# A change to a kernel

A Trainium2 kernel in Tile. Each change is traced through the code before it is run; then its result is given, and at the end why.

## The inputs

From the reference program:

~~~python
D_MODEL = 1024
BATCH = 1
SEQ = 1024
DEPTH = 1
GDN_HEADS = 8
GDN_DK = 128
GDN_DV = 128
GDN_CONV = 4
GDN_CHUNK = 64
MLA_HEADS = 8
MLA_Q_RANK = 384
MLA_KV_RANK = 256
MLA_NOPE = 128
MLA_ROPE = 64
MLA_V = 128
ROPE_THETA = 10000.0
Q_BLOCK = 128
D_FF = 2816
FFN_CONV = 3
EPS = 1e-6
SPLIT_SIZES = (
    3 * GDN_HEADS * GDN_DK if GDN_DK == GDN_DV else 2 * GDN_HEADS * GDN_DK + GDN_HEADS * GDN_DV,
    GDN_HEADS * GDN_DV,
    GDN_HEADS,
    GDN_HEADS,
    MLA_Q_RANK,
    MLA_KV_RANK,
    MLA_ROPE,
    D_MODEL,
    D_MODEL,
)
D_IN = sum(SPLIT_SIZES)
kernel_name = "hybrid_gdn_mla_convffn_block"
_drawn_inputs = setup_inputs
def setup_inputs(seed: int = 0) -> dict:
    key = jax.random.key(seed)
    ks = jax.random.split(key, 24)
    L, D = DEPTH, D_MODEL
    nrm = lambda k, shape, fan: jax.random.normal(k, shape, jnp.float32) * (fan ** -0.5)
    gain = lambda k, n: 1.0 + 0.05 * jax.random.normal(k, (L, n), jnp.float32)
    a_log = jnp.log(jax.random.uniform(ks[3], (L, GDN_HEADS), jnp.float32, 1.0, 16.0))
    dt = jnp.exp(jax.random.uniform(ks[4], (L, GDN_HEADS), jnp.float32, math.log(1e-3), math.log(1e-1)))
    dt_bias = dt + jnp.log(-jnp.expm1(-dt))
    return {
        "x": jax.random.normal(ks[0], (BATCH, SEQ, D), jnp.float32),
        "norm_mix_g": gain(ks[1], D),
        "w_in": nrm(ks[2], (L, D, D_IN), D),
        "conv_qkv_w": nrm(ks[5], (L, GDN_CONV, SPLIT_SIZES[0]), GDN_CONV),
        "gdn_a_log": a_log,
        "gdn_dt_bias": dt_bias,
        "gdn_norm_g": gain(ks[6], GDN_DV),
        "mla_q_norm_g": gain(ks[7], MLA_Q_RANK),
        "w_uq": nrm(ks[8], (L, MLA_Q_RANK, MLA_HEADS * (MLA_NOPE + MLA_ROPE)), MLA_Q_RANK),
        "mla_kv_norm_g": gain(ks[9], MLA_KV_RANK),
        "w_ukv": nrm(ks[10], (L, MLA_KV_RANK, MLA_HEADS * (MLA_NOPE + MLA_V)), MLA_KV_RANK),
        "w_o_gdn": nrm(ks[11], (L, GDN_HEADS * GDN_DV, D), GDN_HEADS * GDN_DV),
        "w_o_mla": nrm(ks[12], (L, MLA_HEADS * MLA_V, D), MLA_HEADS * MLA_V),
        "w_out": nrm(ks[13], (L, D, D), D),
        "norm_ffn_g": gain(ks[14], D),
        "w_up": nrm(ks[15], (L, D, 2 * D_FF), D),
        "conv_ffn_w": nrm(ks[16], (L, FFN_CONV, 2 * D_FF), FFN_CONV),
        "w_down": nrm(ks[17], (L, D_FF, D), D_FF),
        "norm_final_g": 1.0 + 0.05 * jax.random.normal(ks[18], (D,), jnp.float32),
    }
def setup_inputs(seed=0):
    import zlib
    import numpy as np
    out = dict(_drawn_inputs(seed))
    spreads = {}
    factors = {'gdn_norm_g': 14.728, 'mla_q_norm_g': 8.0, 'mla_kv_norm_g': 8.0, 'norm_ffn_g': 5.809}
    for name, (base, spread) in spreads.items():
        noise = np.random.default_rng([zlib.crc32(name.encode()), seed]).standard_normal(out[name].shape)
        drawn = base * np.exp(spread * noise) if base else spread * noise
        out[name] = __import__('jax').numpy.asarray(drawn.astype(out[name].dtype))
    for name, factor in factors.items():
        out[name] = (out[name] * factor).astype(out[name].dtype)
    return out
~~~

## The kernel

This version passes the check below. Parts that the changes do not touch are left out, as marked.

~~~python
from contextlib import ExitStack
import numpy as np
import concourse.bass as bass
import concourse.tile as tile
from concourse import mybir
F32 = mybir.dt.float32
F32R = mybir.dt.float32r
BF16 = mybir.dt.bfloat16
AF = mybir.ActivationFunctionType
ALU = mybir.AluOpType
AX = mybir.AxisListType
PSUM = bass.MemoryType.PSUM
DRAM = bass.MemoryType.DRAM
P = 128
S = 1024
D = 1024
NS = S // P
KD = D // P
H = 8
QR, KVR, ROPE = 384, 256, 64
DFF = 2816
NF = DFF // P
EPS = 1e-6
SCALE = float(128 + ROPE) ** -0.5
BIG = 1e30
OFF_GATE = 3072
OFF_TOK = 4096
N_TOK0 = 400
N_TOK1 = 320
N_TOK = N_TOK0 + N_TOK1
OFF_GA = 4816
OFF_GB = 5840
N_C = QR + KVR + ROPE
BLK = 16
NB = P // BLK
# ... lines 36 to 58 left out
def f(ap):
    return ap.bitcast(F32)
class Block:
    def __init__(self, ctx, tc, ins, out, dbg=None):
        self.ctx, self.tc, self.nc = ctx, tc, tc.nc
        self.i, self.out, self.dbg = ins, out, dbg
        self.const = self.pool(ctx, "const")
        self.dram = ctx.enter_context(tc.tile_pool(name="dram", bufs=1, space=DRAM))
        self.load_constants()
    def dump(self, name, ap):
        if self.dbg is not None and name in self.dbg:
            self.nc.sync.dma_start(out=self.dbg[name], in_=ap)
    def load_constants(self):
        nc, const = self.nc, self.const
        mats = const.tile([P, 7, P], F32, name="mats")
        nc.scalar.dma_start(out=mats[:, 0, :], in_=self.i["c_mats"][:, 0, :])
        self.ident, self.tri, self.strict, self.ones = (mats[:, n, :] for n in range(4))
        self.blk, self.lvl = mats[:, 4, :], {BLK: mats[:, 5, :], 2 * BLK: mats[:, 6, :]}
        self.mats = mats
        pw = const.tile([P, 2, NS], F32, name="pw")
        nc.vector.memset(pw[:, 0, :], -0.5)
        nc.vector.memset(pw[:, 1, :], 0.5)
        self.mhalf, self.phalf = pw[:, 0, :], pw[:, 1, :]
    def load_small(self, stage):
# ... lines 83 to 85 left out
        neg = stage.tile([P, 2, P], F32, name="neg")
        nc.sync.dma_start(out=neg, in_=i["c_mats"][:, 7:9, :])
        bfm = const.tile([P, 3, P], BF16, name="bfm")
        nc.vector.tensor_copy(out=bfm[:, 0, :], in_=self.ident)
        nc.vector.tensor_copy(out=bfm[:, 1:3, :], in_=neg)
        self.identb, self.negq, self.negt = (bfm[:, n, :] for n in range(3))
        eye = const.tile([NS * NB, BLK, BLK], F32, name="eye")
        nc.gpsimd.memset(eye, 0.0)
# ... lines 94 to 96 left out
        rows = stage.tile([P, 3, P], F32, name="rows")
        nc.vector.memset(rows, 0.0)
        nc.sync.dma_start(out=rows[0:96, 0, :], in_=i["conv_qkv_w"][0].rearrange("j (n p) -> (j n) p", p=P))
        for r, name in ((96, "mla_q_norm_g"), (99, "mla_kv_norm_g"), (101, "gdn_norm_g")):
            n = i[name].shape[1] // P
            nc.sync.dma_start(out=rows[r:r + n, 0, :], in_=i[name][0].rearrange("(n p) -> n p", p=P))
        cf = i["conv_ffn_w"][0].rearrange("j (n p) -> (j n) p", p=P)
        nc.sync.dma_start(out=rows[:, 1, :], in_=cf[0:P])
        nc.sync.dma_start(out=rows[0:3 * 2 * NF - P, 2, :], in_=cf[P:])
        cols = const.tile([P, 3, P], F32, name="cols")
        ps = self.bank("sc", (P, 4, P))
        for n in range(3):
            nc.tensor.transpose(ps[:, n, :], rows[:, n, :], self.ident)
        nc.scalar.copy(out=cols, in_=ps[:, 0:3, :])
        self.cw = cols[:, 0, 0:96].rearrange("p (j n) -> p n j", j=4)
        self.g_c, self.g_gdn = cols[:, 0, 96:101], cols[:, 0, 101:102]
        self.cf = cols[:, 1:3, :].rearrange("p a b -> p (a b)")[:, :3 * 2 * NF].rearrange("p (j n) -> p n j", j=3)
        ad = const.tile([P, 2, H], F32, name="ad")
        nc.sync.dma_start(out=ad[:, 0, :], in_=i["gdn_a_log"].partition_broadcast(P))
        nc.sync.dma_start(out=ad[:, 1, :], in_=i["gdn_dt_bias"].partition_broadcast(P))
        self.a_log, self.dt_bias = ad[:, 0, :], ad[:, 1, :]
    def pool(self, c, name, bufs=1, **kw):
        return c.enter_context(self.tc.tile_pool(name=name, bufs=bufs, reuse_waits="tile", **kw))
    def phase(self, c, wname, width, wbufs, **banks):
        self.wp, self.ww, self.wb = self.pool(c, wname), width, wbufs
        self.ps = self.pool(c, wname + "_ps", space=PSUM)
        self.banks = banks
    def wtile(self, name, kt, n, dt=F32R):
        t = self.wp.tile([P, self.ww], dt, name=name, bufs=self.wb[{"raw": 0}.get(name, 1)])
        return t[:, :kt * n].rearrange("p (k n) -> p k n", k=kt)
    def bank(self, tag, shape=(P, 512)):
        return self.ps.tile(list(shape), F32, name=tag, bufs=self.banks[tag])
    def load_rope(self, pool):
        rope = pool.tile([P, 2, NS, ROPE], F32, name="rope")
        self.nc.sync.dma_start(out=rope, in_=self.i["c_rope"])
        self.rope_c, self.rope_s = rope[:, 0], rope[:, 1]
    def load_w(self, src, kt, n, keep=None, tag="w"):
        nc = self.nc
        raw = self.wtile("raw", kt, n, F32)
        nc.sync.dma_start(out=raw, in_=src)
        if keep is None:
            hi, lo = self.wtile(tag + "hi", kt, n), self.wtile(tag + "lo", kt, n)
        else:
            hi, lo = keep
        nc.scalar.copy(out=hi, in_=raw)
        nc.vector.tensor_tensor(out=lo, in0=raw, in1=f(hi), op=ALU.subtract)
        return hi, lo
    def rows(self, w):
        return w.rearrange("(k p) n -> p k n", p=P)
    def rstd(self, pool, ss, n, name):
        nc = self.nc
        m = ss.shape[-1]
        ms = pool.tile([P, m], F32, name=name + "_ms")
        nc.vector.tensor_scalar(out=ms, in0=ss, scalar1=1.0 / n, scalar2=EPS, op0=ALU.mult, op1=ALU.add)
        r = pool.tile([P, m], F32, name=name + "_r")
        nc.gpsimd.tensor_tensor(out=r, in0=ms, in1=self.mhalf[:, :m], op=ALU.pow)
        return r
    def mm3(self, ps, l, r, first, last):
        nc = self.nc
        (lh, ll), (rh, rl) = l, r
        nc.tensor.matmul(ps, lhsT=ll, rhs=rh, start=first, stop=False)
        nc.tensor.matmul(ps, lhsT=lh, rhs=rh, start=False, stop=False)
        nc.tensor.matmul(ps, lhsT=lh, rhs=rl, start=False, stop=last)
    def proj(self, ps, w, rhs, kt):
        nc = self.nc
        (wh, wl), (rh, rl) = w, rhs
        for k in range(kt):
            for n in range(2):
                c = slice(n * 512, (n + 1) * 512)
                nc.tensor.matmul(ps[:, n, :], lhsT=wl[:, k, :], rhs=rh[:, k, c], start=k == 0, stop=False)
            for n in range(2):
                c = slice(n * 512, (n + 1) * 512)
                nc.tensor.matmul(ps[:, n, :], lhsT=wh[:, k, :], rhs=rh[:, k, c], start=False, stop=False)
                nc.tensor.matmul(ps[:, n, :], lhsT=wh[:, k, :], rhs=rl[:, k, c], start=False, stop=k == kt - 1)
    def norm_transpose(self, xt, gb, pool, hT, s, tag):
        nc = self.nc
        h = pool.tile([P, D], F32, name="h")
        ss = pool.tile([P, 1], F32, name="ss")
        nc.scalar.activation(out=h, in_=xt, func=AF.Square, accum_out=ss)
        r = self.rstd(pool, ss, D, "rs")
        nc.vector.scalar_tensor_tensor(out=h, in0=xt, scalar=r, in1=gb, op0=ALU.mult, op1=ALU.mult)
        for half in range(2):
            ps = self.bank(tag, (P, 4, P))
            for k in range(4):
                kk = half * 4 + k
                nc.tensor.transpose(ps[:, k, :], h[:, kk * P:(kk + 1) * P], self.ident)
            hi = hT[0][:, half * 4:half * 4 + 4, s * P:(s + 1) * P]
            lo = hT[1][:, half * 4:half * 4 + 4, s * P:(s + 1) * P]
            nc.scalar.copy(out=hi, in_=ps)
            nc.vector.tensor_tensor(out=lo, in0=ps, in1=f(hi), op=ALU.subtract)
    def mix_in(self, hT):
        nc, tc, i = self.nc, self.tc, self.i
        with ExitStack() as c:
            p1 = self.pool(c, "p1", 2)
            p1c = self.pool(c, "p1c", 1)
            gb = p1c.tile([P, D], F32, name="gmix")
            whi = p1c.tile([P, KD, N_TOK], F32R, name="wt_hi")
            wlo = p1c.tile([P, KD, N_TOK], F32R, name="wt_lo")
            ab = p1c.tile([P, NS, 2 * H], F32, name="ab")
            cT = p1c.tile([P, 6, S], F32, name="cT")
            for s in range(NS):
                xt = p1.tile([P, D], F32, name="xt")
# ... lines 199 to 208 left out
            for s in range(NS):
# ... lines 210 to 219 left out
                cn = p1.tile([P, N_C], F32, name="cn")
                ss = p1.tile([P, 2], F32, name="ssc")
# ... lines 222 to 230 left out
                t2 = p1.tile([P, ROPE], F32, name="t2")
# ... lines 232 to 248 left out
    def decays(self, pool, ab):
# ... lines 250 to 252 left out
        t = lambda name: pool.tile(sh, F32, name=name)
# ... lines 254 to 256 left out
        xa, e, q, s2, acc = t("sp_x"), t("sp_e"), t("sp_q"), t("sp_s2"), t("sp_acc")
# ... lines 258 to 262 left out
        nc.vector.reciprocal(out=q, in_=q)
        nc.vector.tensor_tensor(out=q, in0=q, in1=e, op=ALU.mult)
        nc.vector.tensor_tensor(out=s2, in0=q, in1=q, op=ALU.mult)
        terms = list(range(19, 0, -2))
# ... lines 267 to 273 left out
        na = pool.tile([P, H], F32, name="na")
        nc.scalar.activation(out=na, in_=self.a_log, func=AF.Exp)
        nc.vector.tensor_scalar(out=na, in0=na, scalar1=-1.0, scalar2=None, op0=ALU.mult)
        mk = lambda name: const.tile(sh, F32, name=name)
# ... lines 278 to 286 left out
    def gdn_conv(self, g, hT, col, out=None):
        nc = self.nc
        w = self.load_w(self.rows(self.i["w_in"][0][:, col:col + P]), KD, P)
        ps = self.bank("mm", (P, 2, 512))
        self.proj(ps, w, hT, KD)
        src = ps.rearrange("p a b -> p (a b)")
        acc = g.tile([P, S], F32, name="acc", bufs=3)
# ... lines 294 to 301 left out
    def gdn_gate(self, g, hT, h):
        gate = g.tile([P, S], F32, name="gate")
        w = self.load_w(self.rows(self.i["w_in"][0][:, OFF_GATE + h * P:OFF_GATE + (h + 1) * P]), KD, P)
        ps = self.bank("mm", (P, 2, 512))
        self.proj(ps, w, hT, KD)
        self.nc.scalar.activation(out=gate, in_=ps.rearrange("p a b -> p (a b)"), func=AF.Silu)
        return gate
    def gdn_prepare(self, g, h, kq, vt):
        nc = self.nc
        sm = lambda: self.bank("pp", (P, 4, P))
        bcc = lambda ap: ap.unsqueeze(1).to_broadcast([P, NS, P])
        ktok = g.tile([P, NS, P], F32, name="ktok", bufs=2)
        vhat = g.tile([P, NS, P], F32, name="vhat", bufs=2)
        junk = g.tile([P, P], BF16, name="junkp")
        st = lambda name, w=NS: g.tile([P, w], F32, name=name, bufs=2)
        ssk, nk, nrm, cj, cje, ssq = st("ssk"), st("nk"), st("nrm"), st("cj"), st("cje"), st("ssq")
# ... lines 318 to 326 left out
        nc.vector.reciprocal(out=cj, in_=nk)
# ... lines 328 to 336 left out
        sqq = g.tile([P, S], F32, name="bt", bufs=2)
        nc.gpsimd.tensor_tensor(out=sqq.rearrange("p (c i) -> p c i", i=P), in0=kq[:, :, 1, :], in1=kq[:, :, 1, :], op=ALU.mult)
        ps = self.bank("pp")
# ... lines 340 to 342 left out
        lg = g.tile([P, NS, P], F32, name="bt", bufs=2)
        nc.gpsimd.tensor_tensor(out=lg, in0=bcc(self.strict), in1=self.glog[:, h, :].unsqueeze(2).to_broadcast([P, NS, P]), op=ALU.mult)
        dt = g.tile([P, NS, P], F32, name="dt")
# ... lines 346 to 351 left out
        ma = g.tile([P, NS, 2, P], F32, name="ma", bufs=2)
# ... lines 353 to 357 left out
        return dict(ktok=ktok, vhat=vhat, ma=ma, cje=cje, ssq=ssq, xc=self.gdn_blocks(g, h, ma[:, :, 0, :]))
    def gdn_blocks(self, g, h, mt):
# ... lines 360 to 363 left out
        mb = g.tile([NS * NB, BLK, BLK], F32, name="mb")
        nc.gpsimd.dma_start(out=mb, in_=bass.AP(md.tensor, md.offset, [[plane // NB, NS * NB], [P, BLK], [1, BLK]]))
        xb = g.tile([NS * NB, BLK, BLK], F32, name="xb")
        nc.vector.tensor_copy(out=xb, in_=self.eye_blk)
        tmp = g.tile([NS * NB, BLK, BLK], F32, name="xtmp")
# ... lines 369 to 375 left out
        xc = g.tile([P, NS, BLK], F32, name="xc", bufs=2)
        nc.gpsimd.dma_start(out=xc, in_=bass.AP(xd.tensor, xd.offset, [[BLK, P], [NB * BLK * BLK, NS], [1, BLK]]))
        return xc
    def gdn_inverse(self, g, ma, xc):
        nc = self.nc
        bank = lambda: self.bank("pp", (P, 4, P))
# ... lines 382 to 384 left out
        xx = g.tile([P, NS, P], F32, name="xx")
# ... lines 386 to 388 left out
        xt = g.tile([P, NS, P], F32, name="xt", bufs=2)
        for cs, cc in halves:
# ... lines 391 to 394 left out
        tt = g.tile([P, NS, P], F32, name="tt")
        hp = P // 2
        for b in (BLK, 2 * BLK):
            bt = g.tile([P, NS, P], F32, name="bt", bufs=2)
# ... lines 399 to 413 left out
        for cs, cc in halves:
# ... lines 415 to 423 left out
    def gdn_scan(self, g, h, kq, pre, xt):
        nc = self.nc
        ktok, vhat, ma, cje = (pre[n] for n in ("ktok", "vhat", "ma", "cje"))
        bank = lambda: self.bank("sc")
        small = lambda name, b=2: g.tile([P, P], F32, name=name, bufs=b)
        o = g.tile([P, NS, P], F32, name="o")
        sso = g.tile([P, NS], F32, name="sso", bufs=2)
        state = None
        for c in range(NS):
# ... lines 433 to 467 left out
            junk = g.tile([P, P], BF16, name="junk")
            nc.scalar.activation(out=junk, in_=o[:, c, :], func=AF.Square, accum_out=sso[:, c:c + 1])
        return o, sso
    def gdn_finish(self, g, h, o, sso, ssq, gate):
        nc = self.nc
        ro = g.tile([P, NS], F32, name="ro", bufs=2)
# ... lines 474 to 484 left out
    def gdn(self, hT):
        with ExitStack() as c:
            g = self.pool(c, "gdn")
            kq, vt, pre, xt = {}, {}, {}, {}
            def keys(h):
                kq[h] = g.tile([P, NS, 2, P], F32, name="kq", bufs=2)
                self.gdn_conv(g, hT, 1024 + h * P, kq[h][:, :, 0, :])
                self.gdn_conv(g, hT, h * P, kq[h][:, :, 1, :])
            def values(h):
                vt[h] = self.gdn_conv(g, hT, 2048 + h * P)
            def prepare(h):
                pre[h] = self.gdn_prepare(g, h, kq[h], vt.pop(h))
            def inverse(h):
                xt[h] = self.gdn_inverse(g, pre[h]["ma"], pre[h]["xc"])
# ... lines 499 to 505 left out
            for h in range(H):
                o, sso = self.gdn_scan(g, h, kq.pop(h), pre[h], xt.pop(h))
                gate = self.gdn_gate(g, hT, h)
                if h + 2 < H:
                    values(h + 2)
                self.branch_gate(g, hT, 2 * h)
                self.gdn_finish(g, h, o, sso, pre.pop(h)["ssq"], gate)
# ... lines 513 to 519 left out
    def branch_gate(self, g, hT, n):
        nc = self.nc
        w = self.load_w(self.rows(self.i["w_in"][0][:, OFF_GA + n * P:OFF_GA + (n + 1) * P]), KD, P)
        ps = self.bank("mm", (P, 2, 512))
        self.proj(ps, w, hT, KD)
        t = g.tile([P, S], F32, name="acc", bufs=3)
        nc.scalar.activation(out=t, in_=ps.rearrange("p a b -> p (a b)"), func=AF.Sigmoid)
        nc.sync.dma_start(out=self.sg_dram[n], in_=t)
    def mla(self):
        nc = self.nc
        with ExitStack() as c:
            m = self.pool(c, "mlac")
            ch, cl = (m.tile([P, 5, S], F32R, name=n) for n in ("cT_hi", "cT_lo"))
            self.kst = m.tile([P, S], F32R, name="kst")
            self.kph = m.tile([P, S], F32R, name="kph")
            self.load_rope(m)
            with ExitStack() as c2:
                mp = self.pool(c2, "mprep", 2)
                for t in range(5):
                    raw = mp.tile([P, S], F32, name="craw")
                    nc.sync.dma_start(out=raw, in_=self.c_dram[t])
                    nc.scalar.copy(out=ch[:, t, :], in_=raw)
                    nc.vector.tensor_tensor(out=cl[:, t, :], in0=raw, in1=f(ch[:, t, :]), op=ALU.subtract)
                raw = mp.tile([P, S], F32, name="craw")
                for u in range(2):
                    nc.sync.dma_start(out=raw[u * ROPE:(u + 1) * ROPE], in_=self.kp_dram)
                nc.scalar.copy(out=self.kph[:ROPE], in_=raw[:ROPE])
                nc.scalar.copy(out=self.kst[ROPE:], in_=raw[ROPE:])
                nc.vector.tensor_tensor(out=self.kst[:ROPE], in0=raw[:ROPE], in1=f(self.kph[:ROPE]), op=ALU.subtract)
            m = self.pool(c, "mla")
            self.cq, self.ckv = [ch[:, 0:3, :], cl[:, 0:3, :]], [ch[:, 3:5, :], cl[:, 3:5, :]]
            qst, vv, qk = {}, {}, {}
            def qpe(h0):
                w = self.load_w_heads(self.i["w_uq"][0], 3, h0, 4, P, ROPE)
                a, b = (m.tile([P, 2, S], F32R, name="qst", bufs=3) for _ in range(2))
                for u in range(2):
                    qst[h0 + u], qst[h0 + 2 + u] = a[:, u, :], b[:, u, :]
                return lambda s: self.mla_qpe(m, s, w, (a, b))
            def values(h0):
                w = self.load_w_heads(self.i["w_ukv"][0], 2, h0, 2, P, P)
                for u in range(2):
                    vv[h0 + u] = [m.tile([P, NS, P], F32R, name=n, bufs=3) for n in ("v_hi", "v_lo")]
                return lambda s2: self.mla_v(s2, w, vv[h0], vv[h0 + 1])
            def qk_of(h):
                qk[h] = [self.mla_qk(m, name, src, rhs, kt, sc) for name, src, rhs, kt, sc in (
                    ("q", self.i["w_uq"][0][:, h * 192:h * 192 + P], self.cq, 3, SCALE),
                    ("k", self.i["w_ukv"][0][:, h * 256:h * 256 + P], self.ckv, 2, 1.0))]
            step = qpe(0)
            for s in range(NS):
                step(s)
            qk_of(0)
            step = values(0)
            for s2 in range(4):
                step(s2)
            for h in range(H):
                more = []
                if h + 1 < H:
                    more.append(lambda: qk_of(h + 1))
                if h % 2 == 1 and h + 1 < H:
                    step = values(h + 1)
                    more += [lambda step=step, s2=s2: step(s2) for s2 in range(4)]
                if h == 2:
                    stepq = qpe(4)
                if h in (2, 3):
                    more += [lambda s=s: stepq(s) for s in range((h - 2) * 4, (h - 2) * 4 + 4)]
                per = -(-len(more) // 4)
                for g in range(NS // 2):
                    self.mla_attend(m, h, g, qk[h], qst[h], vv[h])
                    for fill in more[g * per:(g + 1) * per]:
                        fill()
    def load_w_heads(self, w, kt, h0, nh, off, width):
        nc = self.nc
        src = w.rearrange("(k p) (h e) -> p k h e", p=P, h=H)
        raw = self.wtile("raw", kt, nh * width, F32)
        for k in range(kt):
            nc.sync.dma_start(out=raw[:, k].rearrange("p (h e) -> p h e", h=nh), in_=src[:, k, h0:h0 + nh, off:off + width])
        wh, wl = self.wtile("whi", kt, nh * width), self.wtile("wlo", kt, nh * width)
        nc.scalar.copy(out=wh, in_=raw)
        nc.vector.tensor_tensor(out=wl, in0=raw, in1=f(wh), op=ALU.subtract)
        return wh, wl
    def mla_qpe(self, m, s, w, out):
        nc = self.nc
        wh, wl = w
        cs = slice(s * P, (s + 1) * P)
        ps = self.bank("pj")
        for k in range(3):
            self.mm3(ps[:, :256], (self.cq[0][:, k, cs], self.cq[1][:, k, cs]), (wh[:, k, :], wl[:, k, :]), k == 0, k == 2)
        q = ps[:, :256].rearrange("p (h e) -> p h e", h=4)
        qr = m.tile([P, 4, ROPE], F32, name="qr")
        t2 = m.tile([P, 4, ROPE], F32, name="qr2")
        bc = lambda ap, w: ap.unsqueeze(1).to_broadcast([P, 4, w])
        hf = ROPE // 2
        for o, i0, tab, wd in ((qr, q, self.rope_c[:, s, :], ROPE), (t2[:, :, :hf], q[:, :, hf:], self.rope_s[:, s, :hf], hf),
                               (t2[:, :, hf:], q[:, :, :hf], self.rope_s[:, s, hf:], hf)):
            nc.vector.scalar_tensor_tensor(out=o, in0=i0, scalar=SCALE, in1=bc(tab, wd), op0=ALU.mult, op1=ALU.mult)
        nc.gpsimd.tensor_tensor(out=qr, in0=qr, in1=t2, op=ALU.add)
        qs = m.tile([P, 4, 2, ROPE], F32R, name="qs")
        nc.scalar.copy(out=qs[:, :, 0, :], in_=qr)
        nc.gpsimd.tensor_tensor(out=qs[:, :, 1, :], in0=qr, in1=f(qs[:, :, 0, :]), op=ALU.subtract)
        pt = self.bank("tr", (P, 4, P))
        for hh in range(4):
            nc.tensor.transpose(pt[:, hh, :], f(qs[:, hh]).rearrange("p a b -> p (a b)"), self.ident)
        for u in range(2):
            nc.scalar.copy(out=out[u][:, :, cs], in_=pt[:, 2 * u:2 * u + 2, :])
    def mla_v(self, s2, w, va, vb):
        nc = self.nc
        wh, wl = w
        ps = self.bank("pj", (P, 2, 2, P))
        for u in range(2):
            cs = slice((2 * s2 + u) * P, (2 * s2 + u + 1) * P)
            for k in range(2):
                self.mm3(ps[:, u].rearrange("p h e -> p (h e)"), (self.ckv[0][:, k, cs], self.ckv[1][:, k, cs]),
                         (wh[:, k, :], wl[:, k, :]), k == 0, k == 1)
        o = slice(2 * s2, 2 * s2 + 2)
        for hh, (vh, vl) in enumerate((va, vb)):
            nc.scalar.copy(out=vh[:, o, :], in_=ps[:, :, hh, :])
            nc.vector.tensor_tensor(out=vl[:, o, :], in0=ps[:, :, hh, :], in1=f(vh[:, o, :]), op=ALU.subtract)
    def mla_qk(self, m, name, src, rhs, kt, sc):
        nc = self.nc
        w = self.load_w(self.rows(src), kt, P)
        ps = self.bank("mm", (P, 2, 512))
        self.proj(ps, w, rhs, kt)
        ps = ps.rearrange("p a b -> p (a b)")
        hi = m.tile([P, S], F32R, name=name + "_hi", bufs=2)
        lo = m.tile([P, S], F32R, name=name + "_lo", bufs=2)
        nc.scalar.activation(out=hi, in_=ps, func=AF.Copy, scale=sc)
        nc.vector.scalar_tensor_tensor(out=lo, in0=ps, scalar=sc, in1=f(hi), op0=ALU.mult, op1=ALU.subtract)
        return hi, lo
    def mla_attend(self, m, h, g, qk, qst, v):
        nc = self.nc
        (qh, ql), (kh, kl) = qk
        vh, vl = v
        nj = 2 * g + 2
        pth, ptl = (m.tile([P, 8 if g % 2 else 6, 256], F32R, name=f"{n}{g % 2}") for n in ("pt_hi", "pt_lo"))
        for r in range(2):
            b = 2 * g + r
            nk = (b + 1) * P
            parts = 1 if nk <= 512 else 2
            w = nk // parts
            qc = slice(b * P, b * P + P)
            ps = self.bank("mm", (P, 2, 512))
            terms = [(ql[:, qc], kh), (qh[:, qc], kh), (qh[:, qc], kl),
                     (qst[:, qc], self.kst), (qst[0:ROPE, qc], self.kph[0:ROPE])]
            for t, (l, rr) in enumerate(terms):
                for n in range(parts):
                    nc.tensor.matmul(ps[:, n, :w], lhsT=l, rhs=rr[:, n * w:(n + 1) * w], start=t == 0,
                                     stop=t == len(terms) - 1 and n != parts - 1)
            nc.tensor.matmul(ps[:, parts - 1, w - P:w], lhsT=self.identb, rhs=self.negq, start=False, stop=True)
            sc = ps[:, :parts, :w]
            nm = m.tile([P, 1], F32, name="nm", bufs=4)
            nc.vector.tensor_reduce(out=nm, in_=sc, axis=AX.XY, op=ALU.max, negate=True)
            pr = m.tile([P, S], F32, name="pr", bufs=2)
            sm = m.tile([P, 1], F32, name="smx", bufs=4)
            nc.scalar.activation(out=pr[:, :nk].rearrange("p (a b) -> p a b", a=parts), in_=sc, func=AF.Exp, bias=nm, accum_out=sm)
            rs = m.tile([P, 1], F32, name="rsx", bufs=4)
            nc.vector.reciprocal(out=rs, in_=sm)
            nc.vector.tensor_scalar(out=pr[:, :nk], in0=pr[:, :nk], scalar1=rs, scalar2=None, op0=ALU.mult)
            for j0 in range(0, b + 1, 4):
                j1 = min(j0 + 4, b + 1)
                pt = self.bank("tr", (P, 4, P))
                for j in range(j0, j1):
                    nc.tensor.transpose(pt[:, j - j0, :], pr[:, j * P:(j + 1) * P], self.ident)
                hi = pth[:, j0:j1, r * P:(r + 1) * P]
                lo = ptl[:, j0:j1, r * P:(r + 1) * P]
                nc.scalar.copy(out=hi, in_=pt[:, :j1 - j0, :])
                nc.vector.tensor_tensor(out=lo, in0=pt[:, :j1 - j0, :], in1=f(hi), op=ALU.subtract)
        po = self.bank("po")
        for j in range(nj):
            q0 = P if j == nj - 1 else 0
            self.mm3(po[:, q0:256], (vh[:, j, :], vl[:, j, :]), (pth[:, j, q0:], ptl[:, j, q0:]), j == 0, j == nj - 1)
        ob = m.tile([P, 256], F32, name="ob", bufs=2)
        nc.scalar.copy(out=ob, in_=po[:, :256])
        nc.sync.dma_start(out=self.ob_dram[h, :, g * 256:(g + 1) * 256], in_=ob)
    def load_split_rows(self, pool, src):
        nc = self.nc
        hi = pool.tile([P, H, S], F32R, name="o_hi")
        lo = pool.tile([P, H, S], F32R, name="o_lo")
        for h in range(H):
            t = pool.tile([P, S], F32, name="o_raw", bufs=2)
            nc.sync.dma_start(out=t, in_=src[h])
            nc.scalar.copy(out=hi[:, h, :], in_=t)
            nc.vector.tensor_tensor(out=lo[:, h, :], in0=t, in1=f(hi[:, h, :]), op=ALU.subtract)
        return hi, lo
    def merge(self, mg):
        nc, tc = self.nc, self.tc
        for br, (src, wn) in enumerate(((self.oa_dram, "w_o_gdn"), (self.ob_dram, "w_o_mla"))):
            with ExitStack() as c:
                pool = self.pool(c, f"br{br}", 1)
                o = self.load_split_rows(pool, src)
                for n in range(KD):
                    w = self.load_w(self.rows(self.i[wn][0][:, n * P:(n + 1) * P]), KD, P)
                    sg = pool.tile([P, S], F32, name="sg2", bufs=2)
                    nc.sync.dma_start(out=sg, in_=self.sg_dram[br * KD + n])
                    ps = self.bank("mm", (P, 2, 512))
                    self.proj(ps, w, o, KD)
                    y = ps.rearrange("p a b -> p (a b)")
                    if br == 0:
                        nc.vector.tensor_tensor(out=mg[:, n, :], in0=y, in1=sg, op=ALU.mult)
                    else:
                        t = pool.tile([P, S], F32, name="mt", bufs=2)
                        nc.vector.tensor_tensor(out=t, in0=y, in1=sg, op=ALU.mult)
                        nc.gpsimd.tensor_tensor(out=mg[:, n, :], in0=mg[:, n, :], in1=t, op=ALU.add)
    def out_proj(self, mg, x2):
        nc, tc, i = self.nc, self.tc, self.i
        with ExitStack() as c:
            pool = self.pool(c, "outp", 1)
            hi = pool.tile([P, KD, D], F32R, name="wo_hi")
            lo = pool.tile([P, KD, D], F32R, name="wo_lo")
            for k in range(KD):
                self.load_w(i["w_out"][0, k * P:(k + 1) * P, :].unsqueeze(1), 1, D, keep=(hi[:, k:k + 1, :], lo[:, k:k + 1, :]))
            for s in range(NS):
                cs = slice(s * P, (s + 1) * P)
                mh = pool.tile([P, KD, P], F32R, name="mh", bufs=2)
                ml = pool.tile([P, KD, P], F32R, name="ml", bufs=2)
                nc.scalar.copy(out=mh, in_=mg[:, :, cs])
                nc.vector.tensor_tensor(out=ml, in0=mg[:, :, cs], in1=f(mh), op=ALU.subtract)
                xr = pool.tile([P, D], F32, name="xr", bufs=2)
                nc.sync.dma_start(out=xr, in_=i["x"][0, cs, :])
                ps = self.bank("mm", (P, 2, 512))
                for k in range(KD):
                    for n in range(2):
                        ns = slice(n * 512, n * 512 + 512)
                        nc.tensor.matmul(ps[:, n, :], lhsT=ml[:, k, :], rhs=hi[:, k, ns], start=k == 0, stop=False)
                    for n in range(2):
                        ns = slice(n * 512, n * 512 + 512)
                        nc.tensor.matmul(ps[:, n, :], lhsT=mh[:, k, :], rhs=hi[:, k, ns], start=False, stop=False)
                        nc.tensor.matmul(ps[:, n, :], lhsT=mh[:, k, :], rhs=lo[:, k, ns], start=False, stop=k == KD - 1)
                nc.vector.tensor_tensor(out=x2[:, s, :], in0=ps.rearrange("p a b -> p (a b)"), in1=xr, op=ALU.add)
    def ffn(self, x2):
        nc, tc, i = self.nc, self.tc, self.i
        with ExitStack() as c:
            pool = self.pool(c, "ffn")
            h2 = [pool.tile([P, KD, S], F32R, name=n) for n in ("h2_hi", "h2_lo")]
            gb = pool.tile([P, D], F32, name="gain")
# ... lines 754 to 758 left out
            gf = pool.tile([P, D], F32, name="gain")
# ... lines 760 to 762 left out
            def up(ft):
                us = []
                for part in range(2):
# ... lines 766 to 770 left out
                    acc = pool.tile([P, S], F32, name="u", bufs=3)
                    nc.scalar.activation(out=acc, in_=src, func=AF.Copy, scale=self.cf[:, n, 2:3])
                    for j in (1, 0):
                        d = 2 - j
                        nc.vector.scalar_tensor_tensor(out=acc[:, d:], in0=src[:, :S - d], scalar=self.cf[:, n, j:j + 1],
                                                       in1=acc[:, d:], op0=ALU.mult, op1=ALU.add)
                    us.append(acc)
                nc.scalar.activation(out=us[0], in_=us[0], func=AF.Silu)
                ah = pool.tile([P, S], F32R, name="a_hi", bufs=4)
                al = pool.tile([P, S], F32R, name="a_lo", bufs=4)
                eng = nc.vector if ft == NF - 1 else nc.gpsimd
                eng.tensor_tensor(out=us[0], in0=us[0], in1=us[1], op=ALU.mult)
                nc.scalar.copy(out=ah, in_=us[0])
                nc.vector.tensor_tensor(out=al, in0=us[0], in1=f(ah), op=ALU.subtract)
                acts[ft] = (ah, al)
            def down(group, last):
                ws = [self.load_w(i["w_down"][0, ft * P:(ft + 1) * P, :].unsqueeze(1), 1, D, tag="d") for ft in group]
                for s in range(NS):
                    cs = slice(s * P, (s + 1) * P)
                    for n in range(2):
                        ns = slice(n * 512, n * 512 + 512)
                        ps = self.bank("sm")
                        for t, ft in enumerate(group):
                            (ah, al), (wh, wl) = acts[ft], ws[t]
                            self.mm3(ps, (ah[:, cs], al[:, cs]), (wh[:, 0, ns], wl[:, 0, ns]), t == 0, t == len(group) - 1)
                        nc.vector.tensor_tensor(out=x2[:, s, ns], in0=x2[:, s, ns], in1=ps, op=ALU.add)
                    if last:
                        o = pool.tile([P, S], F32, name="u", bufs=3)
                        ss = pool.tile([P, 1], F32, name="fs", bufs=2)
                        nc.scalar.activation(out=o, in_=x2[:, s, :], func=AF.Square, accum_out=ss)
                        r = self.rstd(pool, ss, D, "fr")
                        nc.vector.scalar_tensor_tensor(out=o, in0=x2[:, s, :], scalar=r, in1=gf, op0=ALU.mult, op1=ALU.mult)
                        nc.sync.dma_start(out=self.out[0, s * P:(s + 1) * P, :], in_=o)
            for n, group in enumerate(groups):
                for ft in group:
                    up(ft)
                if n:
                    down(groups[n - 1], False)
            down(groups[-1], True)
    def run(self):
        tc = self.tc
        self.c_dram = self.dram.tile([5, P, S], F32, name="c_dram")
        self.kp_dram = self.dram.tile([ROPE, S], F32, name="kp_dram")
        self.oa_dram = self.dram.tile([H, P, S], F32, name="oa_dram")
        self.ob_dram = self.dram.tile([H, P, S], F32, name="ob_dram")
        self.md_dram = [self.dram.tile([NS * (P * P + P)], F32, name=f"md{n}_dram") for n in range(2)]
        self.xd_dram = [self.dram.tile([NS * NB * BLK * BLK], F32, name=f"xd{n}_dram") for n in range(2)]
        self.sg_dram = self.dram.tile([2 * KD, P, S], F32, name="sg_dram")
        with ExitStack() as c:
            with ExitStack() as c1:
                self.phase(c1, "wa", 1024, (3, 2), mm=2, pp=2, sc=2)
                self.mix_in_all(c1)
            with ExitStack() as c1:
                self.phase(c1, "wb", 768, (2, 2), mm=2, tr=2, po=1, pj=1)
                self.mla()
            xp = self.pool(c, "x2")
            x2 = xp.tile([P, NS, D], F32, name="x2")
            with ExitStack() as c1:
                self.phase(c1, "wc", 1024, (3, 2), mm=3, sm=2)
                mg = self.pool(c1, "mg").tile([P, KD, S], F32, name="mg")
                self.merge(mg)
                self.out_proj(mg, x2)
            with ExitStack() as c1:
                self.phase(c1, "wd", 1024, (3, 2), mm=3, sm=2)
                self.ffn(x2)
    def mix_in_all(self, c):
        hp = self.pool(c, "hT")
        hT = [hp.tile([P, KD, S], F32R, name=n) for n in ("hT_hi", "hT_lo")]
        self.mix_in(hT)
        self.gdn(hT)
def hybrid_block(tc, ins, out):
    with ExitStack() as ctx:
        Block(ctx, tc, ins, out).run()
_INS = ["x", "norm_mix_g", "w_in", "conv_qkv_w", "gdn_a_log", "gdn_dt_bias", "gdn_norm_g", "mla_q_norm_g", "w_uq",
        "mla_kv_norm_g", "w_ukv", "w_o_gdn", "w_o_mla", "w_out", "norm_ffn_g", "w_up", "conv_ffn_w", "w_down",
        "norm_final_g"]
_OUTS = [((1, 1024, 1024), "float32")]
def kernel(**inputs):
    import concourse.bacc as _bacc
    from concourse.bass_utils import run_bass_kernel_spmd as _run
    nc = _bacc.Bacc("TRN2", target_bir_lowering=False, num_devices=1)
    arrays, args = {}, {}
    host = {n: np.ascontiguousarray(inputs[n]) for n in _INS}
    host["c_mats"], host["c_rope"] = host_constants()
    for name, a in host.items():
        arrays[f"in_{name}_dram"] = a
        args[name] = nc.dram_tensor(f"in_{name}_dram", a.shape, mybir.dt.from_np(a.dtype), kind="ExternalInput").ap()
    shape, dtype = _OUTS[0]
    out = nc.dram_tensor("out_0_dram", shape, mybir.dt.from_np(np.dtype(dtype)), kind="ExternalOutput").ap()
    with tile.TileContext(nc) as tc:
        hybrid_block(tc, args, out)
    r = _run(nc, [arrays], core_ids=[0])
    return r.results[0]["out_0_dram"]
~~~

## The check

Each version is built for the chip and then run in the instruction-level simulator with its race detector on. The run must end, and the outputs must be finite and agree with the reference within bounds. A version can fail by a data race, a semaphore race, a deadlock, NaN or inf, wrong values, a read of memory that it has not written, or a refusal by the build. The simulator fills memory that was never written with NaN and refuses most reads of bytes that still belong to an earlier tile. Tile gives a tile its slot at its first write; tiles of one tag take their slots in the order in which the code first writes them, while other ready work may be reordered; a deadlock over slots is found when the kernel is built.

## Change 1, to the kernel above

~~~diff
--- before.py
+++ after.py
@@ -117,12 +117,13 @@
         self.a_log, self.dt_bias = ad[:, 0, :], ad[:, 1, :]
     def pool(self, c, name, bufs=1, **kw):
         return c.enter_context(self.tc.tile_pool(name=name, bufs=bufs, reuse_waits="tile", **kw))
-    def phase(self, c, wname, width, wbufs, **banks):
-        self.wp, self.ww, self.wb = self.pool(c, wname), width, wbufs
-        self.ps = self.pool(c, wname + "_ps", space=PSUM)
+    def phase(self, c, name, weights, **banks):
+        self.wp, self.wt = self.pool(c, name), weights
+        self.ps = self.pool(c, name + "_ps", space=PSUM)
         self.banks = banks
-    def wtile(self, name, kt, n, dt=F32R):
-        t = self.wp.tile([P, self.ww], dt, name=name, bufs=self.wb[{"raw": 0}.get(name, 1)])
+    def wtile(self, tag, part, kt, n, dt=F32R):
+        size, bufs = self.wt[tag]
+        t = self.wp.tile([P, size], dt, name=tag + part, bufs=bufs)
         return t[:, :kt * n].rearrange("p (k n) -> p k n", k=kt)
     def bank(self, tag, shape=(P, 512)):
         return self.ps.tile(list(shape), F32, name=tag, bufs=self.banks[tag])
@@ -132,10 +133,10 @@
         self.rope_c, self.rope_s = rope[:, 0], rope[:, 1]
     def load_w(self, src, kt, n, keep=None, tag="w"):
         nc = self.nc
-        raw = self.wtile("raw", kt, n, F32)
+        raw = self.wtile("raw", "", kt, n, F32)
         nc.sync.dma_start(out=raw, in_=src)
         if keep is None:
-            hi, lo = self.wtile(tag + "hi", kt, n), self.wtile(tag + "lo", kt, n)
+            hi, lo = self.wtile(tag, "hi", kt, n), self.wtile(tag, "lo", kt, n)
         else:
             hi, lo = keep
         nc.scalar.copy(out=hi, in_=raw)
@@ -550,50 +551,54 @@
             self.cq, self.ckv = [ch[:, 0:3, :], cl[:, 0:3, :]], [ch[:, 3:5, :], cl[:, 3:5, :]]
             qst, vv, qk = {}, {}, {}
             def qpe(h0):
-                w = self.load_w_heads(self.i["w_uq"][0], 3, h0, 4, P, ROPE)
+                w = self.load_w_heads("r", self.i["w_uq"][0], 3, h0, 4, P, ROPE)
                 a, b = (m.tile([P, 2, S], F32R, name="qst", bufs=3) for _ in range(2))
                 for u in range(2):
                     qst[h0 + u], qst[h0 + 2 + u] = a[:, u, :], b[:, u, :]
                 return lambda s: self.mla_qpe(m, s, w, (a, b))
             def values(h0):
-                w = self.load_w_heads(self.i["w_ukv"][0], 2, h0, 2, P, P)
+                w = self.load_w_heads("v", self.i["w_ukv"][0], 2, h0, 2, P, P)
                 for u in range(2):
                     vv[h0 + u] = [m.tile([P, NS, P], F32R, name=n, bufs=3) for n in ("v_hi", "v_lo")]
                 return lambda s2: self.mla_v(s2, w, vv[h0], vv[h0 + 1])
             def qk_of(h):
-                qk[h] = [self.mla_qk(m, name, src, rhs, kt, sc) for name, src, rhs, kt, sc in (
-                    ("q", self.i["w_uq"][0][:, h * 192:h * 192 + P], self.cq, 3, SCALE),
-                    ("k", self.i["w_ukv"][0][:, h * 256:h * 256 + P], self.ckv, 2, 1.0))]
-            step = qpe(0)
+                def parts():
+                    for name, src, rhs, kt, sc in (("q", self.i["w_uq"][0][:, h * 192:h * 192 + P], self.cq, 3, SCALE),
+                                                   ("k", self.i["w_ukv"][0][:, h * 256:h * 256 + P], self.ckv, 2, 1.0)):
+                        w = self.load_w(self.rows(src), kt, P)
+                        out = [m.tile([P, S], F32R, name=f"{name}_{x}", bufs=2) for x in ("hi", "lo")]
+                        qk.setdefault(h, []).append(out)
+                        for n in range(2):
+                            yield lambda: self.mla_qk(w, rhs, kt, n, sc, out)
+                return parts()
+            step, stepv, proj = qpe(0), values(0), qk_of(0)
             for s in range(NS):
                 step(s)
-            qk_of(0)
-            step = values(0)
-            for s2 in range(4):
-                step(s2)
+                if s % 2:
+                    stepv(s // 2)
+                    next(proj)()
             for h in range(H):
-                more = []
-                if h + 1 < H:
-                    more.append(lambda: qk_of(h + 1))
+                proj = qk_of(h + 1) if h + 1 < H else None
                 if h % 2 == 1 and h + 1 < H:
-                    step = values(h + 1)
-                    more += [lambda step=step, s2=s2: step(s2) for s2 in range(4)]
+                    stepv = values(h + 1)
                 if h == 2:
-                    stepq = qpe(4)
-                if h in (2, 3):
-                    more += [lambda s=s: stepq(s) for s in range((h - 2) * 4, (h - 2) * 4 + 4)]
-                per = -(-len(more) // 4)
-                for g in range(NS // 2):
-                    self.mla_attend(m, h, g, qk[h], qst[h], vv[h])
-                    for fill in more[g * per:(g + 1) * per]:
-                        fill()
-    def load_w_heads(self, w, kt, h0, nh, off, width):
+                    step = qpe(4)
+                for b in range(NS):
+                    self.mla_attend(m, h, b, qk[h], qst[h], vv[h])
+                    if proj and b % 2 == 0:
+                        next(proj)()
+                    if b % 2 == 1:
+                        if h % 2 == 1 and h + 1 < H:
+                            stepv(b // 2)
+                        if h in (2, 3):
+                            step((h - 2) * 4 + b // 2)
+    def load_w_heads(self, tag, w, kt, h0, nh, off, width):
         nc = self.nc
         src = w.rearrange("(k p) (h e) -> p k h e", p=P, h=H)
-        raw = self.wtile("raw", kt, nh * width, F32)
+        raw = self.wtile("raw", "", kt, nh * width, F32)
         for k in range(kt):
             nc.sync.dma_start(out=raw[:, k].rearrange("p (h e) -> p h e", h=nh), in_=src[:, k, h0:h0 + nh, off:off + width])
-        wh, wl = self.wtile("whi", kt, nh * width), self.wtile("wlo", kt, nh * width)
+        wh, wl = self.wtile(tag, "hi", kt, nh * width), self.wtile(tag, "lo", kt, nh * width)
         nc.scalar.copy(out=wh, in_=raw)
         nc.vector.tensor_tensor(out=wl, in0=raw, in1=f(wh), op=ALU.subtract)
         return wh, wl
@@ -634,59 +639,59 @@
         for hh, (vh, vl) in enumerate((va, vb)):
             nc.scalar.copy(out=vh[:, o, :], in_=ps[:, :, hh, :])
             nc.vector.tensor_tensor(out=vl[:, o, :], in0=ps[:, :, hh, :], in1=f(vh[:, o, :]), op=ALU.subtract)
-    def mla_qk(self, m, name, src, rhs, kt, sc):
-        nc = self.nc
-        w = self.load_w(self.rows(src), kt, P)
-        ps = self.bank("mm", (P, 2, 512))
-        self.proj(ps, w, rhs, kt)
-        ps = ps.rearrange("p a b -> p (a b)")
-        hi = m.tile([P, S], F32R, name=name + "_hi", bufs=2)
-        lo = m.tile([P, S], F32R, name=name + "_lo", bufs=2)
+    def mla_qk(self, w, rhs, kt, n, sc, out):
+        nc = self.nc
+        ps = self.bank("pj")
+        cs = slice(n * 512, (n + 1) * 512)
+        for k in range(kt):
+            self.mm3(ps, (w[0][:, k, :], w[1][:, k, :]), (rhs[0][:, k, cs], rhs[1][:, k, cs]), k == 0, k == kt - 1)
+        hi, lo = out[0][:, cs], out[1][:, cs]
         nc.scalar.activation(out=hi, in_=ps, func=AF.Copy, scale=sc)
         nc.vector.scalar_tensor_tensor(out=lo, in0=ps, scalar=sc, in1=f(hi), op0=ALU.mult, op1=ALU.subtract)
-        return hi, lo
-    def mla_attend(self, m, h, g, qk, qst, v):
+    def mla_attend(self, m, h, b, qk, qst, v):
         nc = self.nc
         (qh, ql), (kh, kl) = qk
         vh, vl = v
-        nj = 2 * g + 2
-        pth, ptl = (m.tile([P, 8 if g % 2 else 6, 256], F32R, name=f"{n}{g % 2}") for n in ("pt_hi", "pt_lo"))
-        for r in range(2):
-            b = 2 * g + r
-            nk = (b + 1) * P
-            parts = 1 if nk <= 512 else 2
-            w = nk // parts
-            qc = slice(b * P, b * P + P)
-            ps = self.bank("mm", (P, 2, 512))
-            terms = [(ql[:, qc], kh), (qh[:, qc], kh), (qh[:, qc], kl),
-                     (qst[:, qc], self.kst), (qst[0:ROPE, qc], self.kph[0:ROPE])]
-            for t, (l, rr) in enumerate(terms):
-                for n in range(parts):
-                    nc.tensor.matmul(ps[:, n, :w], lhsT=l, rhs=rr[:, n * w:(n + 1) * w], start=t == 0,
-                                     stop=t == len(terms) - 1 and n != parts - 1)
-            nc.tensor.matmul(ps[:, parts - 1, w - P:w], lhsT=self.identb, rhs=self.negq, start=False, stop=True)
-            sc = ps[:, :parts, :w]
-            nm = m.tile([P, 1], F32, name="nm", bufs=4)
-            nc.vector.tensor_reduce(out=nm, in_=sc, axis=AX.XY, op=ALU.max, negate=True)
-            pr = m.tile([P, S], F32, name="pr", bufs=2)
-            sm = m.tile([P, 1], F32, name="smx", bufs=4)
-            nc.scalar.activation(out=pr[:, :nk].rearrange("p (a b) -> p a b", a=parts), in_=sc, func=AF.Exp, bias=nm, accum_out=sm)
-            rs = m.tile([P, 1], F32, name="rsx", bufs=4)
-            nc.vector.reciprocal(out=rs, in_=sm)
-            nc.vector.tensor_scalar(out=pr[:, :nk], in0=pr[:, :nk], scalar1=rs, scalar2=None, op0=ALU.mult)
-            for j0 in range(0, b + 1, 4):
-                j1 = min(j0 + 4, b + 1)
-                pt = self.bank("tr", (P, 4, P))
-                for j in range(j0, j1):
-                    nc.tensor.transpose(pt[:, j - j0, :], pr[:, j * P:(j + 1) * P], self.ident)
-                hi = pth[:, j0:j1, r * P:(r + 1) * P]
-                lo = ptl[:, j0:j1, r * P:(r + 1) * P]
-                nc.scalar.copy(out=hi, in_=pt[:, :j1 - j0, :])
-                nc.vector.tensor_tensor(out=lo, in0=pt[:, :j1 - j0, :], in1=f(hi), op=ALU.subtract)
+        g, r = b // 2, b % 2
+        if r == 0:
+            self.pt = tuple(m.tile([P, 8 if g % 2 else 6, 256], F32R, name=f"{n}{g % 2}") for n in ("pt_hi", "pt_lo"))
+        pth, ptl = self.pt
+        nk = (b + 1) * P
+        parts = 1 if nk <= 512 else 2
+        w = nk // parts
+        qc = slice(b * P, b * P + P)
+        ps = self.bank("mm", (P, 2, 512))
+        terms = [(ql[:, qc], kh), (qh[:, qc], kh), (qh[:, qc], kl),
+                 (qst[:, qc], self.kst), (qst[0:ROPE, qc], self.kph[0:ROPE])]
+        for t, (l, rr) in enumerate(terms):
+            for n in range(parts):
+                nc.tensor.matmul(ps[:, n, :w], lhsT=l, rhs=rr[:, n * w:(n + 1) * w], start=t == 0,
+                                 stop=t == len(terms) - 1 and n != parts - 1)
+        nc.tensor.matmul(ps[:, parts - 1, w - P:w], lhsT=self.identb, rhs=self.negq, start=False, stop=True)
+        sc = ps[:, :parts, :w]
+        nm = m.tile([P, 1], F32, name="nm", bufs=4)
+        nc.vector.tensor_reduce(out=nm, in_=sc, axis=AX.XY, op=ALU.max, negate=True)
+        pr = m.tile([P, S], F32, name="pr", bufs=2)
+        sm = m.tile([P, 1], F32, name="smx", bufs=4)
+        nc.scalar.activation(out=pr[:, :nk].rearrange("p (a b) -> p a b", a=parts), in_=sc, func=AF.Exp, bias=nm, accum_out=sm)
+        rs = m.tile([P, 1], F32, name="rsx", bufs=4)
+        nc.vector.reciprocal(out=rs, in_=sm)
+        nc.vector.tensor_scalar(out=pr[:, :nk], in0=pr[:, :nk], scalar1=rs, scalar2=None, op0=ALU.mult)
+        for j0 in range(0, b + 1, 4):
+            j1 = min(j0 + 4, b + 1)
+            pt = self.bank("tr", (P, 4, P))
+            for j in range(j0, j1):
+                nc.tensor.transpose(pt[:, j - j0, :], pr[:, j * P:(j + 1) * P], self.ident)
+            hi = pth[:, j0:j1, r * P:(r + 1) * P]
+            lo = ptl[:, j0:j1, r * P:(r + 1) * P]
+            nc.scalar.copy(out=hi, in_=pt[:, :j1 - j0, :])
+            nc.vector.tensor_tensor(out=lo, in0=pt[:, :j1 - j0, :], in1=f(hi), op=ALU.subtract)
+        if r == 0:
+            return
         po = self.bank("po")
-        for j in range(nj):
-            q0 = P if j == nj - 1 else 0
-            self.mm3(po[:, q0:256], (vh[:, j, :], vl[:, j, :]), (pth[:, j, q0:], ptl[:, j, q0:]), j == 0, j == nj - 1)
+        for j in range(b + 1):
+            q0 = P if j == b else 0
+            self.mm3(po[:, q0:256], (vh[:, j, :], vl[:, j, :]), (pth[:, j, q0:], ptl[:, j, q0:]), j == 0, j == b)
         ob = m.tile([P, 256], F32, name="ob", bufs=2)
         nc.scalar.copy(out=ob, in_=po[:, :256])
         nc.sync.dma_start(out=self.ob_dram[h, :, g * 256:(g + 1) * 256], in_=ob)
@@ -818,20 +823,20 @@
         self.sg_dram = self.dram.tile([2 * KD, P, S], F32, name="sg_dram")
         with ExitStack() as c:
             with ExitStack() as c1:
-                self.phase(c1, "wa", 1024, (3, 2), mm=2, pp=2, sc=2)
+                self.phase(c1, "wa", dict(raw=(1024, 3), w=(1024, 2)), mm=2, pp=2, sc=2)
                 self.mix_in_all(c1)
             with ExitStack() as c1:
-                self.phase(c1, "wb", 768, (2, 2), mm=2, tr=2, po=1, pj=1)
+                self.phase(c1, "wb", dict(raw=(768, 2), w=(384, 2), v=(512, 1), r=(768, 1)), mm=2, tr=2, po=1, pj=1)
                 self.mla()
             xp = self.pool(c, "x2")
             x2 = xp.tile([P, NS, D], F32, name="x2")
             with ExitStack() as c1:
-                self.phase(c1, "wc", 1024, (3, 2), mm=3, sm=2)
+                self.phase(c1, "wc", dict(raw=(1024, 3), w=(1024, 2)), mm=3, sm=2)
                 mg = self.pool(c1, "mg").tile([P, KD, S], F32, name="mg")
                 self.merge(mg)
                 self.out_proj(mg, x2)
             with ExitStack() as c1:
-                self.phase(c1, "wd", 1024, (3, 2), mm=3, sm=2)
+                self.phase(c1, "wd", dict(raw=(1024, 3), w=(1024, 2), d=(1024, 2)), mm=3, sm=2)
                 self.ffn(x2)
     def mix_in_all(self, c):
         hp = self.pool(c, "hT")
~~~

### Trace

1. The hunks, in order.
- `phase`/`wtile`: size and bufs per weight tag; tile names are `tag + part`.
- `load_w`: the same names "raw", "whi", "wlo", "dhi", "dlo".
- `mla`: rope weights move to "rhi"/"rlo", value weights to "vhi"/"vlo"; `qk_of` becomes a generator of four half projections; fills are interleaved per block `b`.
- `load_w_heads`: takes a tag.
- `mla_qk`: one 512-column half in bank "pj" in place of two banks of "mm".
- `mla_attend`: one query block per call; `self.pt` carries the pt tiles from r=0 to r=1.
- `run`: weight dictionaries per phase; bank counts unchanged.

2. Tags and sizes. wa, wc: raw=(1024,3), w=(1024,2), equal to the old `(3, 2)`. wd adds d=(1024,2), what "dhi" received before. Callers of `load_w` in mix_in, gdn and ffn are partly left out and are not guessed at. In wb: rope 3·4·64 = 768 fits raw and r; values 2·2·128 = 512 fits v; q 3·128 = 384 and k 256 fit w=384.

3. SBUF in phase wb, per partition. Weights before: raw 2·3072 + whi, wlo 4·3072 = 18432 bytes. After: raw 6144; w 4·1536 = 6144; v 2·2048 = 4096; r 2·3072 = 6144; total 22528. Growth 4096 bytes. The other pools:
- mlac: 2·20480 + 2·4096 + rope 4096 = 53248.
- mla: qst 24576; v_hi, v_lo 24576; q, k 4·2·4096 = 32768; qr, qr2, qs 4096; pt0 12288; pt1 16384; pr 8192; ob 2048; twelve small slots, a few hundred bytes; about 125300.
- const: mats 3584, bfm 768, eye 1024, cols 1536, small items, and the tiles of `decays`, left out; at least 7000.
The sum is about 208100 against 229376 − 16384, about 208 KiB, the usable size by the Trainium skill ("SBUF — State Buffer"). About 4900 bytes remain for unprinted const tiles. A `glog[:, h, :]`-shaped tile is 8·8·4 = 256 bytes, so a handful fit. mprep closes before `mla` opens. The printed tiles fit; the margin is thin.

4. Does the generator's lambda bind late? `yield lambda: self.mla_qk(w, rhs, kt, n, sc, out)` is called as `next(proj)()`, while the generator is suspended at that yield. So n, w, out hold the current values. The four calls give q n=0, q n=1, k n=0, k n=1. Prologue: s = 1, 3, 5, 7 give four calls. Head loop: b = 0, 2, 4, 6 give four calls for h+1, and for h=7 `proj` is None. A generator object is truthy, so `if proj` holds. `qk[h+1]` is [q, k] after the third call and fully written after the fourth, before head h+1 unpacks it.

5. `mla_qk` values. `mm3(ps, (w hi, w lo), (rhs hi, rhs lo))` gives wl·rh + wh·rh + wh·rl, the terms of `proj`. `ps` is [128, 512] fp32, one bank, with `start` on k=0's first matmul and `stop` at k = kt−1. `rhs[0][:, k, cs]` is 512 wide. ScalarE writes `hi` from PSUM; VectorE takes `ps` as its single PSUM input and `f(hi)` from SBUF. Tile orders the two same-bank readers, and the read of `hi` forces that order anyway. "pj" now holds tiles of shape (P,512) and (P,2,2,P), each 2 KiB. Banks: mm 4, tr 2, po 1, pj 1 = 8.

6. "pj" with one slot. Each pj tile is written by TensorE and released by copies that also need a destination slot. Can such a slot depend on work that needs a later pj tile? Attention uses mm, tr and po only. The destinations are examined next.

7. q_hi, k_hi (bufs 2). Head h+1's tiles take the slot of head h−1, whose readers are all traced earlier. No cycle forms.

8. v_hi, v_lo (bufs 3). `values(0)` writes vv0, vv1. At h=1, `stepv(0)` follows attend b=1 and first writes vv2 (third slot) and vv3, which needs vv0's slot; vv0's last reader is head 0's `po` group at b=7, traced earlier. At h=3, vv4 takes vv1's slot and vv5 takes vv2's, heads 1 and 2 being done. At h=5, vv6 takes vv3's and vv7 takes vv4's. `stepv(b // 2)` for b = 1, 3, 5, 7 covers s2 = 0..3, so all eight blocks are written before head h+1.

9. qst (bufs 3). a0 holds heads 0, 1 and b0 heads 2, 3. `qpe(4)` at h=2 first writes a1, b1 in `step(0)` after b=1: a1 takes the third slot, b1 takes a0's, last read by head 1. Steps run s = 0..3 at h=2 and 4..7 at h=3; the name `step` is not rebound at h=3, since values use `stepv`. All 1024 columns exist before head 4.

10. Weight slots. r has one slot: the second load at h=2 waits for the readers of the first, `step(0..7)` of the prologue. v has one slot: `values(2)` at h=1 waits for the prologue's `stepv`, `values(4)` for those of h=1. w has two: each pair is consumed within two calls, before the next-but-one load. raw has two: each is released by its own copy and subtract, which wait only on slots shown above to free from earlier-traced work. Every slot wait points backwards in trace order, so no deadlock arises.

11. `self.pt`. At r=0 tiles are made under tag `pt_hi{g%2}`, reused at r=1 of the same g; fills between them do not touch `self.pt`. For g=0: b=0 writes j=0, columns 0:128; b=1 writes j=0, 1, columns 128:256. The `po` loop runs `range(b + 1)` = nj, reading j=0 columns 0:256 and j=1 with `q0 = P`, columns 128:256; all written. For g=2: b=5 needs j up to 5, inside depth 6. For g=3: b=7 needs j up to 7, depth 8; j=7 is read only from column 128. `j == b` equals the old `j == nj - 1`, because b = 2g+1. The `ob_dram` slice still uses g.

12. Prologue reads. `stepv` reads `ckv`, `step` and `mla_qk` read `cq` and `ckv`, all written in mprep earlier. `mla_qpe` uses "tr" tiles, each released by its two copies into qst slots that are free or freed by step 9.

13. Weighing. No race, unwritten read, wrong index or slot cycle was found. The riskiest new access is the first write of `b1` and `vv[h0 + 1]` while the single pj or a tr bank is held; it closes on `bufs=3`, which hands them slots of heads already finished. The remaining risk is the 4096-byte growth against a thin SBUF margin that includes unprinted const tiles. The forecast is a pass.

Verdict before the run: it passes the check (chance of passing: 77 in 100).

### Result

The version passed the check.

## Why change 1 passed

A near version deadlocked:

~~~text
DeadlockException: Deadlock detected!
Tile whi_7575 (needed by I-7577, InstTensorCopy from kernel.py::141) is waiting for a slot of tag 'whi' (without tag= or offset=, a tile's tag is its name) of pool 'wb' (bufs=2); all of that tag's slots are held by whi_7487, whi_7496.
Tile raw_7859 (needed by I-7860, InstDMACopy from kernel.py::136) is waiting for a slot of tag 'raw' (without tag= or offset=, a tile's tag is its name) of pool 'wb' (bufs=2); all of that tag's slots are held by raw_7573, raw_7743.
If the tiles on a line above must be live at the same time, raise bufs= for their tag or give some of them another tag.
  line 864, in kernel: with tile.TileContext(nc) as tc:
~~~

From that version to this one (the hunks that bear on the fault; one other is left out):

~~~diff
--- before.py
+++ after.py
@@ -118,10 +118,11 @@
     def pool(self, c, name, bufs=1, **kw):
         return c.enter_context(self.tc.tile_pool(name=name, bufs=bufs, reuse_waits="tile", **kw))
-    def phase(self, c, wname, width, wbufs, **banks):
-        self.wp, self.ww, self.wb = self.pool(c, wname), width, wbufs
-        self.ps = self.pool(c, wname + "_ps", space=PSUM)
+    def phase(self, c, name, weights, **banks):
+        self.wp, self.wt = self.pool(c, name), weights
+        self.ps = self.pool(c, name + "_ps", space=PSUM)
         self.banks = banks
-    def wtile(self, name, kt, n, dt=F32R):
-        t = self.wp.tile([P, self.ww], dt, name=name, bufs=self.wb[{"raw": 0}.get(name, 1)])
+    def wtile(self, tag, part, kt, n, dt=F32R):
+        size, bufs = self.wt[tag]
+        t = self.wp.tile([P, size], dt, name=tag + part, bufs=bufs)
         return t[:, :kt * n].rearrange("p (k n) -> p k n", k=kt)
     def bank(self, tag, shape=(P, 512)):
@@ -551,5 +552,5 @@
             qst, vv, qk = {}, {}, {}
             def qpe(h0):
-                w = self.load_w_heads(self.i["w_uq"][0], 3, h0, 4, P, ROPE)
+                w = self.load_w_heads("r", self.i["w_uq"][0], 3, h0, 4, P, ROPE)
                 a, b = (m.tile([P, 2, S], F32R, name="qst", bufs=3) for _ in range(2))
                 for u in range(2):
@@ -557,5 +558,5 @@
                 return lambda s: self.mla_qpe(m, s, w, (a, b))
             def values(h0):
-                w = self.load_w_heads(self.i["w_ukv"][0], 2, h0, 2, P, P)
+                w = self.load_w_heads("v", self.i["w_ukv"][0], 2, h0, 2, P, P)
                 for u in range(2):
                     vv[h0 + u] = [m.tile([P, NS, P], F32R, name=n, bufs=3) for n in ("v_hi", "v_lo")]
@@ -592,11 +593,11 @@
                         if h in (2, 3):
                             step((h - 2) * 4 + b // 2)
-    def load_w_heads(self, w, kt, h0, nh, off, width):
+    def load_w_heads(self, tag, w, kt, h0, nh, off, width):
         nc = self.nc
         src = w.rearrange("(k p) (h e) -> p k h e", p=P, h=H)
-        raw = self.wtile("raw", kt, nh * width, F32)
+        raw = self.wtile("raw", "", kt, nh * width, F32)
         for k in range(kt):
             nc.sync.dma_start(out=raw[:, k].rearrange("p (h e) -> p h e", h=nh), in_=src[:, k, h0:h0 + nh, off:off + width])
-        wh, wl = self.wtile("whi", kt, nh * width), self.wtile("wlo", kt, nh * width)
+        wh, wl = self.wtile(tag, "hi", kt, nh * width), self.wtile(tag, "lo", kt, nh * width)
         nc.scalar.copy(out=wh, in_=raw)
         nc.vector.tensor_tensor(out=wl, in0=raw, in1=f(wh), op=ALU.subtract)
@@ -823,18 +824,18 @@
         with ExitStack() as c:
             with ExitStack() as c1:
-                self.phase(c1, "wa", 1024, (3, 2), mm=2, pp=2, sc=2)
+                self.phase(c1, "wa", dict(raw=(1024, 3), w=(1024, 2)), mm=2, pp=2, sc=2)
                 self.mix_in_all(c1)
             with ExitStack() as c1:
-                self.phase(c1, "wb", 768, (2, 2), mm=2, tr=2, po=1, pj=1)
+                self.phase(c1, "wb", dict(raw=(768, 2), w=(384, 2), v=(512, 1), r=(768, 1)), mm=2, tr=2, po=1, pj=1)
                 self.mla()
             xp = self.pool(c, "x2")
             x2 = xp.tile([P, NS, D], F32, name="x2")
             with ExitStack() as c1:
-                self.phase(c1, "wc", 1024, (3, 2), mm=3, sm=2)
+                self.phase(c1, "wc", dict(raw=(1024, 3), w=(1024, 2)), mm=3, sm=2)
                 mg = self.pool(c1, "mg").tile([P, KD, S], F32, name="mg")
                 self.merge(mg)
                 self.out_proj(mg, x2)
             with ExitStack() as c1:
-                self.phase(c1, "wd", 1024, (3, 2), mm=3, sm=2)
+                self.phase(c1, "wd", dict(raw=(1024, 3), w=(1024, 2), d=(1024, 2)), mm=3, sm=2)
                 self.ffn(x2)
     def mix_in_all(self, c):
~~~

The place most exposed is the prologue of `mla`. `step, stepv, proj = qpe(0), values(0), qk_of(0)` keeps three weight sets live at once. The rope weights are read until `step(7)`, the value weights until `stepv(3)`, and the q weights are loaded at s=1.

In the near version all three came from `self.wtile("whi", ...)` with two slots. The third tile, `whi_7575`, needed by the copy at line 141 in `load_w`, waited on `whi_7487` and `whi_7496`, the rope and value weights that `qpe(0)` and `values(0)` load back to back. Their last readers write later "pj" tiles, which come after the "pj" tile of `mla_qk`, and that tile needs the q weights. The stuck `raw_7859` follows, because `raw_7573` and `raw_7743` are released only after their copies into "whi". The build found the cycle, so no program was produced.

The rule comes from the message and from Tile's slot order: tiles live together need as many slots, or separate tags. This version keeps it through the tags "r" and "v" and `w=(384, 2), v=(512, 1), r=(768, 1)`. Every slot wait then points to earlier work.

The original kernel also shared "whi". There the prologue ran the three sets in sequence, and `mla_qk` wrote "mm". At h=3 the value steps on "pj" could therefore run ahead and free a slot. A run on the chip: not run.

The trace in hindsight. Step 10 decided it: with "r" and "v" on their own tags and "w" alternating q and k, each weight slot waits only on earlier readers. Step 13 ranked the `b1` and `vv[h0 + 1]` writes as the riskiest. The near version's run points instead at the weight tags. Step 3 estimated the tiles of `decays` from left-out lines, and step 2 left the unprinted callers of `load_w` open. The pass settles both: the 4096 added bytes fit and the tags resolve.

To carry over. When a change interleaves steps that used to run in sequence, count for each pool tag how many tiles are live at the busiest point and compare the count with `bufs`. Also check whether their last readers queue behind the waiting tile on another tag, such as a single PSUM bank.
